# Two-layer conditioned trunk with feed-forward, state-space and attention sublayers

A Trainium2 kernel in Tile, and a series of changes to it. Each change is traced through the code, then its result is given.

The kernel runs six sublayers over 256 tokens of width 1024: in each of two layers a feed-forward block, a mixing block (state-space scan plus local attention) and a second feed-forward block. Weights stream over the SP queue into four `raw` slots, and `split_one` turns each half into a `hi` and a `lo` tile so that `mm3` forms a product from three matmuls. The residual stays feature-major in `xt`, modulation vectors come from `ada_unit` on VectorE, and rotation tables are computed by `table_side` in steps that `tick` interleaves with the feed-forward matmuls, then stored to the DRAM tiles `tabd`. Attention bias rows go from `emat` and `tbl` through PSUM and `v` to the DRAM tile `wd`, from which `load_bias` reads them. SP, Pool and Activation keep program order under `manual_schedule`, and Tile's tracked dependencies add every wait between engines and DMAs.

## The inputs

The reference program's inputs, by name, type and shape:

~~~text
x: float32 [1, 256, 1024]
c: float32 [1, 1024]
w_ada: float32 [2, 1024, 9216]
b_ada: float32 [2, 9216]
norm_ffn1: float32 [2, 1024]
w_ffn1_in: float32 [2, 1024, 5632]
w_ffn1_out: float32 [2, 2816, 1024]
norm_mix: float32 [2, 1024]
w_in: float32 [2, 1024, 7168]
rel_bias: float32 [32, 24]
lam_re: float32 [2, 32, 64]
lam_im: float32 [2, 32, 64]
log_dt: float32 [2, 32]
b_re: float32 [2, 32, 64, 16]
b_im: float32 [2, 32, 64, 16]
c_re: float32 [2, 32, 16, 64]
c_im: float32 [2, 32, 16, 64]
d_skip: float32 [2, 32, 16]
w_glu: float32 [2, 512, 2048]
w_attn_proj: float32 [2, 512, 1024]
w_out: float32 [2, 1024, 1024]
norm_ffn2: float32 [2, 1024]
w_ffn2_in: float32 [2, 1024, 5632]
w_ffn2_out: float32 [2, 2816, 1024]
final_norm: float32 [1024]
~~~

## The kernel

This version passes the check below. Parts that the changes do not touch are left out, as marked.

~~~python
import math
from contextlib import ExitStack
import numpy as np
import concourse.bass as bass
import concourse.tile as tile
from concourse import mybir
from concourse._compat import with_exitstack
F32 = mybir.dt.float32
F32R = mybir.dt.float32r
I32 = mybir.dt.int32
AF = mybir.ActivationFunctionType
ALU = mybir.AluOpType
E = mybir.EngineType
PSUM = bass.MemoryType.PSUM
DRAM = bass.MemoryType.DRAM
D = 1024
S = 256
L = 2
DFF = 2816
NH = 8
NG = 3
KC = D // 128
FC = DFF // 128
EPS = 1e-6
NEG = -1e30
GROUPS = ((128, 1), (512, 4), (2048, 16))
BLOCKS = ((0, -1), (0, 0), (1, 0), (2, 0), (0, 1))
NB = len(BLOCKS)
RAW = 4
NHB = 7
M0 = 6
X0 = 12, 19, 31, 37
def spread(nw, na):
    o = []
    for i in range(nw):
        o.append("w")
        o += ["a"] * ((i + 1) * na // nw - i * na // nw)
    return o
ADA_IN = (12, None, 12, 12, None, 4)
ADA_OUT = (2, None, 1, 6, None, 0)
ADA_MIX = (None, 10, None, None, 5, None)
BOOT = 8
GPS = 0
MIX0, MIXN = 16, 18
EARLY = 4
SOON = 100
J0 = 2, 0
J2 = 3, 1
NZ = 6
NATIVE = ()
UNITS = 33, 38, 33
def plan_units():
    kinds = []
    for sub in range(3 * L):
        if sub % 3 == 1:
            kinds += ["w"] * MIX0 + spread(MIXN, ADA_MIX[sub]) + ["w"] * (38 - MIX0 - MIXN)
        else:
            n = BOOT // 2 if sub == 0 else 6
            if sub == 0:
                kinds += ["w"] * n + ["a"] * 8
                n = EARLY
                kinds += ["w"] * n
                n += BOOT // 2
            else:
                kinds += ["w"] * n
            kinds += spread(22 - n, ADA_IN[sub]) + spread(8, ADA_OUT[sub]) + ["w"] * 3
    n = {"w": 0, "a": 0}
    order = []
    for k in kinds:
        order.append((k, n[k]))
        n[k] += 1
    return order, n["w"], n["a"]
def ada_chunks(gi):
    o = [(0, 0), (0, 1)] if gi == 0 else [((gi - 1) // 3, 3 * ((gi - 1) % 3) + 2)]
    if 0 < gi < 3 * L:
        o += [(gi // 3, 3 * (gi % 3)), (gi // 3, 3 * (gi % 3) + 1)]
    return o
def permutation():
    i = np.arange(S)
    return 2 * (i % 128) + i // 128
@with_exitstack
def trunk(ctx, tc, xT, cv, par, ssmp, cst, emat, tbl, wada, wpk, bmat, cmat, out):
    nc = tc.nc
    V, A, G, T, SY = nc.vector, nc.scalar, nc.gpsimd, nc.tensor, nc.sync
    order, NW, NA = plan_units()
    base = ctx.enter_context(tc.tile_pool(name="base", bufs=1))
    ring = ctx.enter_context(tc.tile_pool(name="ring", bufs=1))
    pp = ctx.enter_context(tc.tile_pool(name="pp", bufs=8, space=PSUM))
    dr = ctx.enter_context(tc.tile_pool(name="dr", bufs=1, space=DRAM))
    tmp = ctx.enter_context(tc.tile_pool(name="tmp", bufs=2))
    def bank(name):
        return pp.tile([128, 512], F32, tag="ps", name=name)
    pos = {u: i for i, u in enumerate(order)}
    first = [0]
    for sub in range(3 * L):
        first.append(first[-1] + UNITS[sub % 3])
    whole = [first[sub] + j for sub in NATIVE for j in range(2)]
    parts = [i for i in range(2 * NW) if i // 2 not in whole]
    state = {"dma": 0, "done": set(), "low": 0, "split": 0, "half": 0, "ada": 0, "gps": 0}
    raw = {}
    halves = {}
    def pump(lim=len(order)):
        while state["dma"] < lim and state["dma"] < state["low"] + RAW:
            kind, i = order[state["dma"]]
            t = ring.tile([128, 2048], F32, tag="raw", bufs=RAW, name="raw")
            SY.dma_start(out=t, in_=(wpk if kind == "w" else wada)[i])
            raw[(kind, i)] = t
            state["dma"] += 1
    def finish(u):
        state["done"].add(pos[u])
        while state["low"] in state["done"]:
            state["low"] += 1
        pump()
    def take_ada():
        while state["ada"] >= 8 and state["low"] < len(order) and order[state["low"]][0] == "a":
            ada_unit()
    def split_one(low=None):
        if state["split"] == len(parts):
            return
        if low is None:
            low = V
            if state["gps"]:
                low = G
                state["gps"] -= 1
        i = parts[state["split"]]
        u = ("w", i // 2)
        assert u in raw, (u, state["dma"], state["low"], order[state["low"]])
        src = raw[u][:, (i % 2) * 1024:(i % 2) * 1024 + 1024]
        if 3 <= i < BOOT:
            hi, lo = (boot.tile([128, 8, 128], F32R, name=f"w{n}{i}") for n in ("hi", "lo"))
        else:
            hi = ring.tile([128, 8, 128], F32R, tag="hi", bufs=NHB, name="whi")
            lo = ring.tile([128, 8, 128], F32R, tag="lo", bufs=NHB, name="wlo")
        A.copy(out=hi.rearrange("p a b -> p (a b)"), in_=src)
        low.tensor_sub(out=lo.rearrange("p a b -> p (a b)"), in0=src, in1=hi.rearrange("p a b -> p (a b)"))
        halves[state["split"]] = (hi, lo)
        state["split"] += 1
        if i % 2:
            finish(u)
            del raw[u]
            take_ada()
    def look():
        lim = min(state["half"] + NHB, len(parts))
        while state["split"] < lim and ("w", parts[state["split"]] // 2) in raw:
            split_one()
    def half(ahead=True):
        i = state["half"]
        if ahead:
            look()
        assert i in halves, (i, state["split"], state["dma"], state["low"], order[state["low"]])
        state["half"] += 1
        return halves.pop(i)
    def several(n):
        i = state["half"]
        state["half"] += n
        return [halves.pop(i + j) for j in range(n)]
    cur = [None, 0]
    def wtile():
        if cur[0] is None or cur[1] == 8:
            cur[0], cur[1] = half(), 0
        k = cur[1]
        cur[1] += 1
        return cur[0][0][:, k, :], cur[0][1][:, k, :]
    def mm3(ps, wh, wl, hh, hl, start, stop):
        T.matmul(ps, lhsT=wh, rhs=hl, start=start, stop=False)
        T.matmul(ps, lhsT=wh, rhs=hh, start=False, stop=False)
        T.matmul(ps, lhsT=wl, rhs=hh, start=False, stop=stop)
    cs = base.tile([128, 385], F32, name="cs")
    prm = base.tile([128, 208], F32, name="prm")
    cb = base.tile([128, D], F32, name="cb")
    xt = base.tile([128, KC, S], F32, name="xt")
    xs = [xt[:, k, :] for k in range(KC)]
    prep_ctx = ExitStack()
    prep = prep_ctx.enter_context(tc.tile_pool(name="prep", bufs=1))
    ssp = prep.tile([128, 96], F32, name="ssp")
    A.dma_start(out=cb[0:1], in_=cv)
    SY.dma_start(out=xt, in_=xT)
    pump(1)
    SY.dma_start(out=cs[:, 0:129], in_=cst[:, 0:129])
    pump()
    SY.dma_start(out=prm, in_=par)
    SY.dma_start(out=ssp, in_=ssmp)
    ident = cs[:, 0:128]
    ones = cs[:, 128:129]
    tvec = cs[:, 129:385]
    norms = [prm[:, 8 * i:8 * i + 8] for i in range(7)]
    bada = [prm[:, 56 + 72 * l:56 + 72 * l + 72] for l in range(L)]
    dskip = prm[:, 200:208]
    one = prep.tile([1, 128], F32, name="one")
    V.memset(one, 1.0)
    cpi = base.tile([128, 2], F32, name="cpi")
    for i, v in enumerate((-0.25, math.pi / 2)):
        V.memset(cpi[:, i:i + 1], v)
    mod = {}
    agrp = {"gi": 0, "c": 0, "m": None}
    def ada_unit():
        u = ("a", state["ada"])
        state["ada"] += 1
        w = raw.pop(u)
        gi = agrp["gi"]
        if agrp["c"] == 0:
            agrp["m"] = base.tile([128, 24], F32, name="mods", tag="mods", bufs=3)
        m = agrp["m"]
        for j in range(2):
            c = agrp["c"] if gi else 8 * j + agrp["c"] // 2
            wj = w[:, D * j:D * j + D]
            V.tensor_tensor_reduce(out=wj, in0=wj, in1=cb, scale=1.0, scalar=0.0, op0=ALU.mult, op1=ALU.add,
                                   accum_out=m[:, c:c + 1])
            agrp["c"] += 1
        finish(u)
        if gi == 0:
            if agrp["c"] == 16:
# ... lines 213 to 220 left out
    def scale_of(sc, norm):
        s = base.tile([128, 8], F32, name="nscale", tag="nscale", bufs=2)
        V.scalar_tensor_tensor(out=s, in0=sc, scalar=1.0, in1=norm, op0=ALU.add, op1=ALU.mult)
        return s
    MU, AD, SU = ALU.mult, ALU.add, ALU.subtract
    def ts(o, i, s1, op0, s2=None, op1=None):
        if op1 is None:
            V.tensor_scalar(out=o, in0=i, scalar1=s1, scalar2=None, op0=op0)
        else:
            V.tensor_scalar(out=o, in0=i, scalar1=s1, scalar2=s2, op0=op0, op1=op1)
    def tt(o, a, b, op):
        V.tensor_tensor(out=o, in0=a, in1=b, op=op)
    def stt(o, a, s, b, op0, op1):
        V.scalar_tensor_tensor(out=o, in0=a, scalar=s, in1=b, op0=op0, op1=op1)
    stat = {}
    def stat_sq(k):
        t = tmp.tile([128, S], F32, name="sq", tag="sqa" if k == 0 else "sh", bufs=1 if k == 0 else 3)
        A.activation(out=t, in_=xs[k], func=AF.Square)
        stat[k] = t
        if k == 0:
            stat["acc"] = t
    def stat_add(k):
        if k > 0:
            V.tensor_tensor(out=stat["acc"], in0=stat["acc"], in1=stat.pop(k), op=ALU.add)
    def soon(fn):
        def run(*args):
            with tc.high_priority(offset=SOON):
                return fn(*args)
        return run
    @soon
    def stat_mm(*more):
        accs = [stat["acc"], *more]
        stat["ps"] = bank("stat")
        for t in range(2):
            for n, acc in enumerate(accs):
                T.matmul(stat["ps"][:, t:t + 1], lhsT=acc[:, 128 * t:128 * t + 128], rhs=ones, start=n == 0,
                         stop=n == len(accs) - 1)
    @soon
    def rstd_start():
        ms, mh = (tmp.tile([128, 2], F32, name=n, tag=n, bufs=1) for n in ("ms", "mh"))
        i0 = tmp.tile([128, 2], I32, name="ri", tag="ri", bufs=1)
        ts(ms, stat["ps"][:, 0:2], 1.0 / D, MU, EPS, AD)
        ts(i0, ms.bitcast(I32), -0.5, MU, 1597463007.0, AD)
        ts(mh, ms, -0.5, MU)
        ys = [i0.bitcast(F32)[:, c:c + 1] for c in range(2)]
        for n in range(3):
            tn = [tmp.tile([128, 1], F32, name="rt", tag="rt", bufs=4) for c in range(2)]
            yn = [tmp.tile([128, 1], F32, name="rn", tag="rn", bufs=4) for c in range(2)]
            for c in range(2):
                stt(tn[c], ys[c], mh[:, c:c + 1], ys[c], MU, MU)
            for c in range(2):
                stt(yn[c], tn[c], 1.5, ys[c], AD, MU)
            ys = yn
        return ys
    @soon
    def rstd_spread(ys):
        ps = bank("rstd")
        for t in range(2):
            T.matmul(ps[:, 128 * t:128 * t + 128], lhsT=ys[t].to_broadcast([128, 128]), rhs=ident,
                     start=True, stop=True)
        return ps[:, :S]
    def split_act(src, hi, lo):
        A.copy(out=hi, in_=src)
        V.tensor_sub(out=lo, in0=src, in1=hi)
    def h_tiles(r, scale, shift, hh, hl):
        def first(k):
            t = tmp.tile([128, S], F32, name="hn", tag="sh", bufs=3)
            if k % 2:
                stt(t, xs[k], scale[:, k:k + 1], r, MU, MU)
            else:
                tt(t, xs[k], r, MU)
            return t
        t = first(0)
        for k in range(KC):
            hh.append(base.tile([128, S], F32R, name=f"hh{k}", tag=f"hh{k}"))
            hl.append(base.tile([128, S], F32R, name=f"hl{k}", tag=f"hl{k}"))
            b = shift[:, k:k + 1]
            if k % 2:
                A.activation(out=hh[k], in_=t, func=AF.Identity, bias=b)
            else:
                A.activation(out=t, in_=t, func=AF.Identity, scale=scale[:, k:k + 1], bias=b)
                A.copy(out=hh[k], in_=t)
            n = first(k + 1) if k + 1 < KC else None
            if k % 2:
                stt(hl[k], t, b, hh[k], AD, SU)
            else:
                tt(hl[k], t, hh[k], SU)
            t = n
            yield
    @soon
    def add_to_x(k, ps, gate):
        V.scalar_tensor_tensor(out=xs[k], in0=ps, scalar=gate[:, k:k + 1], in1=xs[k], op0=ALU.mult, op1=ALU.add)
    NLT = L * 16
    def small(name, n=NLT, dt=F32):
        return base.tile([128, n], dt, name=name)
    MAGIC = 12582912.0
    LN2H = float(np.float32(0.693359375))
    LN2L = math.log(2.0) - 0.693359375
    def gts(o, i, s1, op0, s2=None, op1=None):
        if op1 is None:
            G.tensor_scalar(out=o, in0=i, scalar1=s1, scalar2=None, op0=op0)
        else:
            G.tensor_scalar(out=o, in0=i, scalar1=s1, scalar2=s2, op0=op0, op1=op1)
    def gtt(o, a, b, op):
        G.tensor_tensor(out=o, in0=a, in1=b, op=op)
    def gstt(o, a, s, b, op0, op1):
        t = base.tile([128, NLT], F32, name="gst", tag="gst", bufs=2)
        gts(t, a, s, op0)
        gtt(o, t, b, op1)
    def emit_exp(o, x, pool):
        n = NLT
        k = pool.tile([128, n], F32, name="e0", tag="e0")
        r = pool.tile([128, n], F32, name="e1", tag="e1")
        p = pool.tile([128, n], F32, name="e2", tag="e2")
        ki = pool.tile([128, n], I32, name="e3", tag="e3")
        k2 = pool.tile([128, n], F32, name="e4", tag="e4")
# ... lines 337 to 357 left out
    def ssm_params(pool):
        lre, lim, ldt = ssp[:, 0:32], ssp[:, 32:64], ssp[:, 64:96]
        def tl(nm):
            return pool.tile([128, NLT], F32, name=nm, tag=nm)
# ... lines 362 to 373 left out
        def trunc(v, bits):
            m, e = math.frexp(v)
            return math.ldexp(math.floor(m * 2 ** bits) / 2 ** bits, e)
# ... lines 377 to 420 left out
    wd = dr.tile([NH, NB, 256], F32, name="wd")
    tabd = [[dr.tile([128, 2, S], F32, name=f"tab{l}_{s}") for s in range(16)] for l in range(L)]
    def table_side(l, pool):
        def turns(s):
            c = 16 * l + s
            p = pool.tile([128, S], F32, name="tp", tag="tp", bufs=3)
            q = pool.tile([128, S], F32, name="tq", tag="tq", bufs=2)
            b = pool.tile([128, S], F32, name="tr", tag="tr", bufs=1)
            A.activation(out=p, in_=tvec, func=AF.Copy, scale=fhi[:, c:c + 1])
            A.activation(out=q, in_=tvec, func=AF.Copy, scale=flo[:, c:c + 1])
            gts(b, p, -0.125, AD, MAGIC, AD)
            gts(b, b, MAGIC, SU)
            gtt(p, p, b, SU)
            gtt(p, p, q, AD)
            return p
        ns = {}
        for s in range(18):
            if s < 16:
                ns[s] = turns(s)
                yield
            if s >= 2:
                n = ns.pop(s - 2)
                tab = pool.tile([128, 2, S], F32, name="tb", tag="tb", bufs=2)
                A.activation(out=tab[:, 0], in_=n, func=AF.Abs)
                A.activation(out=tab[:, 1], in_=n, func=AF.Abs, bias=cpi[:, 0:1])
                A.activation(out=tab, in_=tab, func=AF.Sin, scale=-2.0 * math.pi, bias=cpi[:, 1:2])
                G.dma_start(out=tabd[l][s - 2], in_=tab)
                yield
    def gate_of(sub):
        g = base.tile([128, 8], F32, name="gate", tag="gate", bufs=2)
        ts(g, mod[sub + 1][:, 0:8], 0.5, MU)
        return g
    def pre_of(sub):
        m = mod[sub]
        return scale_of(m[:, 16:24], norms[sub]), m[:, 8:16]
    def make_next(sub, pool):
# ... lines 457 to 459 left out
        if sub in NATIVE:
            z = pool.tile([128, KC, S + 2], F32, name="z")
            A.copy(out=z[:, :, S:S + 2], in_=shift.unsqueeze(2).to_broadcast([128, KC, 2]))
            return scale, shift, z
        z = pool.tile([128, KC, 2, S + 2], F32R, name="z")
# ... lines 465 to 467 left out
        return scale, shift, z
    def z_act(k, nx):
        def scaled():
            if nx:
                o = nx[2][:, k, 0, :S] if len(nx[2].shape) == 4 else nx[2][:, k, :S]
                A.activation(out=o, in_=xs[k], func=AF.Copy, scale=nx[0][:, k:k + 1])
# ... lines 474 to 476 left out
        if k == KC - 1:
            scaled()
    def z_dve(k, nx):
        stat_add(k)
        if nx and len(nx[2].shape) == 4:
            stt(nx[2][:, k, 1, :S], xs[k], nx[0][:, k:k + 1], nx[2][:, k, 0, :S], MU, SU)
    @soon
    def after_x(k, nx):
        if k > 0:
            z_act(k - 1, nx)
        if k > 1:
            z_dve(k - 2, nx)
        if k == KC - 1:
            z_act(k, nx)
            z_dve(k - 1, nx)
            if nx:
                z_dve(k, nx)
            else:
                stat_mm(stat[k])
        if not nx:
            for j in [k - 1] * (k > 0) + [k] * (k == KC - 1):
                A.activation(out=xs[j], in_=xs[j], func=AF.Copy, scale=norms[6][:, j:j + 1])
    side = []
    def tick():
        while side:
            if side[0] is None:
                side.pop(0)
                break
            try:
                next(side[0])
                break
            except StopIteration:
                side.pop(0)
    def first_block(nx, sj, rj):
        scale, shift, z = nx
        look()
        hs = several(4)
        pss = [bank("b1") for _ in range(4)]
        def mm(j, w, k):
            mm3(pss[j][:, :S + 2], w[0][:, k, :], w[1][:, k, :], z[:, k, 0, :], z[:, k, 1, :], k == 0, k == KC - 1)
        hh, hl = [], []
        def steps(n, splits=0):
            for _ in range(n):
                next(ht, None)
            for _ in range(splits):
                split_one()
        for j in range(4):
            for k in range(5):
                mm(j, hs[j], k)
            if j == sj:
                stat_mm()
                ys = rstd_start()
        for j in range(4):
            for k in range(5, KC):
                mm(j, hs[j], k)
            if j == rj:
                rps = rstd_spread(ys)
                rs = tmp.tile([128, S], F32, name="rs", tag="sqa", bufs=1)
                A.copy(out=rs, in_=rps)
                ht = h_tiles(rs, scale, shift, hh, hl)
                steps(3, 1)
            if j == rj + 1:
                steps(3, 1)
        steps(KC)
        for j in range(4, NZ):
            pss.append(bank("b1"))
            w = several(1)[0]
            for k in range(KC):
                mm(j, w, k)
            if j == 4:
                state["gps"] = GPS
            split_one()
        return pss, rs, hh, hl
    def first_sublayer():
        params = ssm_params(prep)
        cps = [bank("c") for n in range(2)]
        for n in range(2):
            T.matmul(cps[n], lhsT=one[0:1], rhs=cb[0:1, 512 * n:512 * n + 512], start=True, stop=True)
        xr = boot.tile([128, KC, S], F32, name="xr")
        for k in range(KC):
            A.activation(out=xr[:, k, :], in_=xs[k], func=AF.Square)
            if k % 2:
                tt(xr[:, k, :], xr[:, k - 1, :], xr[:, k, :], AD)
            if k == 3 or k == 7:
                tt(xr[:, k, :], xr[:, k - 2, :], xr[:, k, :], AD)
        stat["acc"] = boot.tile([128, S], F32, name="sq")
        tt(stat["acc"], xr[:, 3, :], xr[:, 7, :], AD)
        stat_mm()
        split_one()
        split_one()
        eb = boot.tile([33, NB, 256], F32, name="eb")
        tb = boot.tile([33, 24], F32, name="tb")
        SY.dma_start(out=eb, in_=emat)
        SY.dma_start(out=tb, in_=tbl)
        ys = rstd_start()
        for n in range(2):
            A.activation(out=cb[:, 512 * n:512 * n + 512], in_=cps[n], func=AF.Silu)
        split_one()
        split_one()
        ps = rstd_spread(ys)
        r = boot.tile([128, S], F32, name="r0")
        A.copy(out=r, in_=ps)
        for k in range(4):
            gtt(xr[:, k, :], xs[k], r, MU)
        for k in range(4, KC):
            tt(xr[:, k, :], xs[k], r, MU)
            if k % 2:
                split_one()
        for i in range(6, BOOT):
            split_one()
        v = boot.tile([NH, NB, 256], F32, name="vsb")
        vps = [bank("vps") for _ in range(0, NB, 2)]
        for b, (g, d) in enumerate(BLOCKS):
            T.matmul(vps[b // 2][:NH, b % 2 * 256:b % 2 * 256 + 256], lhsT=tb[:, NH * g:NH * g + NH], rhs=eb[:, b, :],
                     start=True, stop=True)
        b1, sc, sh = (boot.tile([128, 8], F32, name=n) for n in ("b1", "sc", "sh"))
        stt(b1, bada[0][:, 8:16], 1.0, norms[0], AD, MU)
        hs = several(BOOT)
        pss = [bank("b1") for _ in range(BOOT)]
        hh, hl, late = [], [], []
        def low():
            if late:
                hl.append(base.tile([128, S], F32R, name=f"hl{len(hl)}", tag=f"hl{len(hl)}"))
                tt(hl[-1], late.pop(0), hh[len(hl) - 1], SU)
        def mms(k):
            for j in range(BOOT):
                T.matmul(pss[j][:, :S], lhsT=hs[j][0][:, k, :], rhs=hh[k], start=k == 0, stop=False)
                T.matmul(pss[j][:, :S], lhsT=hs[j][1][:, k, :], rhs=hh[k], start=False, stop=False)
            for j in range(BOOT):
                T.matmul(pss[j][:, :S], lhsT=hs[j][0][:, k, :], rhs=hl[k], start=False, stop=k == KC - 1)
        for k in range(KC):
            m = ada_unit()
            low()
            if k:
                mms(k - 1)
            A.activation(out=sc[:, k:k + 1], in_=m[:, 8 + k:9 + k], func=AF.Identity, scale=norms[0][:, k:k + 1],
                         bias=b1[:, k:k + 1])
            A.activation(out=sh[:, k:k + 1], in_=m[:, k:k + 1], func=AF.Identity, bias=bada[0][:, k:k + 1])
            t = boot.tile([128, S], F32, name="hb", tag="hb", bufs=2)
            a = base.tile([128, S], F32R, name=f"hh{k}", tag=f"hh{k}")
            A.activation(out=t, in_=xr[:, k, :], func=AF.Identity, scale=sc[:, k:k + 1], bias=sh[:, k:k + 1])
            A.copy(out=a, in_=t)
            hh.append(a)
            late.append(t)
            if k == 0:
                for b in range(0, NB, 2):
                    n = min(NB - b, 2)
                    A.copy(out=v[:, b:b + n, :], in_=vps[b // 2][:NH, :256 * n].rearrange("p (b c) -> p b c", c=256))
        low()
        for n in params:
            pass
        G.dma_start(out=wd, in_=v)
        SY.dma_start(out=cs[:, 129:385], in_=cst[:, 129:385])
        mms(KC - 1)
        split_one()
        split_one()
        return pss, hh, hl
    def backwards(t):
        e = t[:, 127:128]
        return bass.AP(tensor=e.tensor, offset=e.offset, ap=[list(e.ap[0]), [128, 2], [-1, 128]])
    def in_time(t):
        return t.rearrange("p (m k) -> p k m", k=2)
    def first_out(ps, rs):
        t = tmp.tile([128, S], F32, name="fo", tag="sh", bufs=3)
        b = tmp.tile([128, 1], F32, name="fb", tag="fb", bufs=4)
        tt(t, ps[:, :S], rs, MU)
        V.tensor_copy(out=b, in_=ps[:, S:S + 1])
        return t, b
    boot_ctx = ExitStack()
    boot = boot_ctx.enter_context(tc.tile_pool(name="boot", bufs=1))
    def ffn_sub(sub, nx, close):
        if nx is None:
            with tc.manual_schedule():
                pss, hh, hl = first_sublayer()
            rs = None
        else:
            with tc.manual_schedule(engines={E.PE}):
                pss, rs, hh, hl = first_block(nx, *(J2 if sub % 3 == 2 else J0))
        close()
        fctx = ExitStack()
        fp = fctx.enter_context(tc.tile_pool(name=f"ffn{sub}", bufs=1, reuse_waits="tile"))
        if sub in (0, 2):
            side.extend([None] * (21 if sub == 0 else 8) + [table_side(sub // 2, fp)])
        ah, al = [], []
        def flat(t):
            return t.rearrange("p a b -> p (a b)")
        def column(q, j, ahead):
            if pss:
                return pss.pop(0), rs is not None
            ps = bank("pc") if q is None else q
            wh, wl = half(ahead)
            for k in range(KC):
                mm3(ps[:, j * S:j * S + S], wh[:, k, :], wl[:, k, :], hh[k], hl[k], k == 0, k == KC - 1)
            return ps[:, j * S:j * S + S], False
        for p in range(FC // 2):
            sl = fp.tile([128, 2, S], F32, name="sl", tag="sl", bufs=2)
            mu = fp.tile([128, 2, S], F32, name="mu", tag="mu", bufs=2)
            a = fp.tile([128, 2, S], F32R, name=f"ah{p}")
            b = fp.tile([128, 2, S], F32R, name=f"al{p}")
            for g in range(2):
                q = None if len(pss) > 1 else bank("pc")
                whole = not pss
                for j in range(2):
                    ps, rough = column(q, j, p < FC // 2 - 1 or g == 0)
                    if rough:
                        t, c = first_out(ps, rs)
                        if g == 0:
                            A.activation(out=sl[:, j], in_=t, func=AF.Silu, bias=c)
                        else:
                            stt(mu[:, j], t, c, sl[:, j], AD, MU)
                    elif not whole:
                        if g == 0:
                            A.activation(out=sl[:, j], in_=ps[:, :S], func=AF.Silu)
                        else:
                            V.tensor_mul(out=mu[:, j], in0=sl[:, j], in1=ps[:, :S])
                if whole:
                    if g == 0:
                        A.activation(out=flat(sl), in_=q, func=AF.Silu)
                    else:
                        V.tensor_mul(out=flat(mu), in0=flat(sl), in1=q)
                tick()
# ... lines 698 to 701 left out
        gate = gate_of(sub)
        nxt = make_next(sub + 1, fp)
        for d in range(KC):
            ps = bank("fo")
            for k in range(FC):
                wh, wl = wtile()
                mm3(ps[:, :S], wh, wl, ah[k], al[k], k == 0, k == FC - 1)
                if k % 6 == 5:
                    tick()
            add_to_x(d, ps[:, :S], gate)
            after_x(d, nxt)
        while side:
            tick()
        return nxt, fctx.close
    def mix_sub(sub, l, nx, close):
        with tc.manual_schedule(engines={E.PE}):
            pss, rs, hh, hl = first_block(nx, *(J2 if sub % 3 == 2 else J0))
        close()
        mctx = ExitStack()
        mp = mctx.enter_context(tc.tile_pool(name=f"mix{sub}", bufs=1, reuse_waits="tile"))
        if 1:
            sctx = ExitStack()
            sp = sctx.enter_context(tc.tile_pool(name=f"ssm{sub}", bufs=1, reuse_waits="tile"))
            bT = sp.tile([128, 1024], F32, name="bT", tag="pq", bufs=1)
            bh, bl = (sp.tile([128, 2, 4, 128], F32R, name=n) for n in ("bh", "bl"))
            G.dma_start(out=bT, in_=bmat[l].rearrange("p a b c -> p (a b c)"))
            split_act(bT, bh.rearrange("p a b c -> p (a b c)"), bl.rearrange("p a b c -> p (a b c)"))
            tabs, bts = {}, {}
            def load_tab(s):
                tabs[s] = sp.tile([128, 2, S], F32, name="tab", tag="tab", bufs=3)
                G.dma_start(out=tabs[s], in_=tabd[l][s])
            def load_bias(p):
                bts[p] = mp.tile([128, 2, 128 * NB], F32, name="bt", tag="bt", bufs=1)
                row = wd[2 * p, 0:1, :]
                G.dma_start(out=bts[p].rearrange("p a (b c) -> p (a b) c", c=128),
                            in_=bass.AP(tensor=row.tensor, offset=row.offset, ap=[[1, 128], [256, 2 * NB], [1, 128]]))
            for s in range(3):
                load_tab(s)
            load_bias(0)
            cT = sp.tile([128, 2, 16, 16], F32, name="cT", tag="xs", bufs=2)
            ct = sp.tile([128, 2, 16, 16], F32, name="ct", tag="xs", bufs=2)
            cw = sp.tile([128, 2, 16, 32], F32, name="cw")
            G.dma_start(out=cT, in_=cmat[l])
            G.memset(cw, 0.0)
            frb = fre[:, 16 * l:16 * l + 16].unsqueeze(2).to_broadcast([128, 16, 16])
            fib = fim[:, 16 * l:16 * l + 16].unsqueeze(2).to_broadcast([128, 16, 16])
            def ctt(o, a, b, op):
                V.tensor_tensor(out=o, in0=a, in1=b, op=op)
# ... lines 750 to 761 left out
            for j in range(4):
                t, c = first_out(pss.pop(0), rs)
                a = sp.tile([128, S], F32R, name="uh", tag="uh", bufs=4)
                b = sp.tile([128, S], F32R, name="ul", tag="ul", bufs=4)
# ... lines 766 to 772 left out
            def at(slot, fn, *args):
                ev.setdefault(slot, []).append((fn, args))
            def tock():
                for fn, args in ev.pop(now[0], ()):
                    fn(*args)
                now[0] += 1
            prods, yps, bus, yys = {}, {}, {}, {}
            def ssm_in(s):
                q, jj = divmod(s, 4)
                ps = bank("bu")
                r = slice(32 * jj, 32 * jj + 32)
                for i in range(2):
                    for n, (w, u) in enumerate(((bh, ul), (bh, uh), (bl, uh))):
                        T.matmul(ps[:, i * S:i * S + S], lhsT=w[r, i, q, :], rhs=u[q][r], start=n == 0, stop=n == 2,
                                 tile_position=(32 * jj, 0))
                bus[s] = ps
            def ssm_turn(s):
                tab = tabs[s]
                pv = bus.pop(s).rearrange("p (i t) -> p i t", i=2)
                pq = sp.tile([128, 2, 2, S], F32, name="pq", tag="pq", bufs=1)
# ... lines 793 to 798 left out
            def ssm_scan(s):
# ... lines 800 to 805 left out
                x = sp.tile([128, 2, S], F32, name="xs", tag="xs", bufs=2)
# ... lines 807 to 811 left out
            def ssm_out(s):
                q, jj = divmod(s, 4)
                if jj == 1:
                    yps[q] = bank("yps")
                for i in range(2):
                    for j2 in (jj - 1, jj):
                        T.matmul(yps[q][32 * j2:32 * j2 + 32, :S], lhsT=cw[:, i, 4 * q + j2, :],
                                 rhs=prods[4 * q + j2][:, i], start=i == 0, stop=i == 1,
                                 tile_position=(0, 32 * j2))
            def ssm_skip(q):
                yys[q] = tmp.tile([128, S], F32, name="yy", tag="sqa", bufs=1)
                d = dskip[:, 4 * l + q:4 * l + q + 1]
                stt(yys[q], uh[q], d, yps.pop(q)[:, :S], MU, AD)
                stt(yys[q], ul[q], d, yys[q], MU, AD)
            def ssm_gelu(q):
                g = yys[q]
                A.activation(out=g, in_=g, func=AF.Gelu_apprx_tanh)
                yh.append(sp.tile([128, S], F32R, name="yh", tag="uh", bufs=4))
                A.copy(out=yh[q].rearrange("p (k m) -> p k m", k=2), in_=in_time(g))
            def ssm_low(q):
                yl.append(sp.tile([128, S], F32R, name="yl", tag="ul", bufs=4))
                V.tensor_tensor(out=yl[q].rearrange("p (k m) -> p k m", k=2), in0=in_time(yys.pop(q)),
                                in1=yh[q].rearrange("p (k m) -> p k m", k=2), op=SU)
            oh = mp.tile([128, 4, S], F32R, name="oh")
            ol = mp.tile([128, 4, S], F32R, name="ol")
            qk, vv, po, pr, pts, dgs = {}, {}, {}, {}, {}, []
            KTS = (((0, 1), (0, 0), (1, 0), (2, 0)), ((0, 1), (1, 1), (2, 1), (0, 0)))
            def att_s(p, qt):
                t = qk[p]
                pr[p, qt] = [bank("lg") for j in range(2)]
                for n, (g, kt) in enumerate(KTS[qt]):
                    for j in range(2):
                        T.matmul(pr[p, qt][j][:, 128 * n:128 * n + 128],
                                 lhsT=t[64 * j:64 * j + 64, g, 128 * qt:128 * qt + 128],
                                 rhs=t[64 * j:64 * j + 64, 3 + g, 128 * kt:128 * kt + 128],
                                 start=True, stop=True, tile_position=(64 * j, 0))
            def att_max(p, qt, j):
                bt = bts[p]
                lg = mp.tile([128, 512], F32, name="lg", tag="lg", bufs=4)
                st = mp.tile([128, 4], F32, name="st", tag="st", bufs=4)
# ... lines 852 to 857 left out
            def att_exp(p, qt):
                for lg, st in pr[p, qt]:
                    A.activation(out=lg, in_=lg, func=AF.Exp, bias=st[:, 1:2], accum_out=st[:, 2:3])
            def att_norm(p, qt):
                for lg, st in pr[p, qt]:
                    V.reciprocal(out=st[:, 3:4], in_=st[:, 2:3])
                    A.activation(out=lg, in_=lg, func=AF.Copy, scale=st[:, 3:4])
            def att_t(p, qt):
                pts[p, qt] = []
                for lg, st in pr.pop((p, qt)):
                    pt = bank("pt")
                    for n in range(4):
                        T.transpose(pt[:, 128 * n:128 * n + 128], lg[:, 128 * n:128 * n + 128], ident)
                    pts[p, qt].append(pt)
            def att_ev(p, qt):
                o = []
                for pt in pts[p, qt]:
                    ptb = mp.tile([128, 512], F32, name="ptb", tag="ptb", bufs=2)
                    A.copy(out=ptb, in_=pt)
                    o.append(ptb)
                pts[p, qt] = o
# ... lines 879 to 890 left out
            def att_out(p):
                split_act(backwards(po.pop(p)), oh[:, p, :].rearrange("p (k m) -> p k m", k=2),
                          ol[:, p, :].rearrange("p (k m) -> p k m", k=2))
# ... lines 894 to 915 left out
            def v_quad(b):
                t = mp.tile([128, 3, 2, 256], F32, name="vt", tag="vt", bufs=2)
# ... lines 918 to 933 left out
            def qk_pair(p):
                t = mp.tile([128, 6, S], F32, name="qk", tag="qk", bufs=2)
# ... lines 936 to 960 left out
            for i in range(3):
                big = mp.tile([128, 3, 512], F32, name="thb", tag="qk" if i else "vt", bufs=2)
# ... lines 963 to 983 left out
            for dp in range(4):
# ... lines 985 to 991 left out
                tb = mp.tile([128, 512], F32, name="tb", tag="lg", bufs=4)
# ... lines 993 to 996 left out
                for j in range(2):
                    k = 2 * dp + j
                    a = base.tile([128, S], F32R, name=f"hh{k}", tag=f"hh{k}")
                    b = base.tile([128, S], F32R, name=f"hl{k}", tag=f"hl{k}")
# ... lines 1001 to 1006 left out
            nxt = make_next(sub + 1, mctx.enter_context(tc.tile_pool(name=f"z{sub}", bufs=1, reuse_waits="tile")))
# ... lines 1008 to 1029 left out
            def close():
                done()
                prep_ctx.close()
# ... lines 1033 to 1039 left out
def tiles(w):
    k, n = w.shape
    return w.reshape(k // 128, 128, n // 128, 128).transpose(0, 2, 1, 3)
def pack_layer(l, a):
    seq = []
    def cols(t, n):
        seq.append(t[:, n])
    def ffn(w_in, w_out):
        t = tiles(w_in)
        for p in range(FC // 2):
            for half in range(2):
                for j in range(2):
                    cols(t, half * FC + 2 * p + j)
        t = tiles(w_out)
        for d in range(KC):
            cols(t, d)
# ... lines 1056 to 1059 left out
    def vq(b):
        for g in range(NG):
            n = 24 + 4 * g + 2 * b
            seq.append(t[:, n:n + 2].reshape(16, 128, 128))
    def qkp(p):
        for i in range(2):
            for g in range(NG):
                cols(t, 12 * i + 4 * g + p)
# ... lines 1068 to 1090 left out
def t5_bucket(dist):
    max_exact = 16
    d = np.maximum(dist, max_exact).astype(np.float32)
    large = max_exact + (np.log(d / max_exact) / np.log(2048 / max_exact) * (32 - max_exact)).astype(np.int32)
    large = np.minimum(large, 31)
    return np.where(dist < max_exact, dist, large).astype(np.int32)
def layouts(a):
    f = np.float32
    perm = permutation()
    xT = a["x"][0][perm].T.reshape(KC, 128, S).transpose(1, 0, 2)
    par = np.zeros((128, 208), f)
    nm = [a["norm_ffn1"], a["norm_mix"], a["norm_ffn2"]]
    for s in range(6):
        par[:, 8 * s:8 * s + 8] = nm[s % 3][s // 3].reshape(8, 128).T
    par[:, 48:56] = a["final_norm"].reshape(8, 128).T
    for l in range(L):
        par[:, 56 + 72 * l:56 + 72 * l + 72] = a["b_ada"][l].reshape(72, 128).T
    for l in range(L):
        par[:, 200 + 4 * l:204 + 4 * l] = a["d_skip"][l].reshape(4, 128).T
    ssmp = np.zeros((128, 96), f)
    for l in range(L):
        for i, v in enumerate((a["lam_re"][l], a["lam_im"][l], np.repeat(a["log_dt"][l][:, None], 64, axis=1))):
            ssmp[:, 32 * i + 16 * l:32 * i + 16 * l + 16] = v.reshape(16, 128).T
    cst = np.ones((128, 385), f)
    cst[:, 0:128] = np.eye(128)
    cst[:, 129:385] = np.arange(S)
    emat = np.zeros((33, NB, 256), f)
    for b, (g, odd) in enumerate(BLOCKS):
        w, d = GROUPS[g]
        for n in range(256):
            delta = 254 - 2 * n + odd
            if delta >= 0 and delta % d == 0 and delta <= w:
                emat[int(t5_bucket(np.array(delta))), b, n] = 1.0
            else:
                emat[32, b, n] = NEG
    tbl = np.concatenate([a["rel_bias"], np.ones((1, 24), f)], axis=0)
    t = a["w_ada"][0][:, :2 * D].T.reshape(2, 8, 128, 1024).transpose(1, 2, 0, 3)
    wada = [t[:, :, ::1].reshape(8, 128, 2048)]
    for gi in range(1, 3 * L + 1):
        for l, j in ada_chunks(gi):
            w = a["w_ada"][l][:, 1024 * j:1024 * j + 1024].T.reshape(4, 2, 128, 1024).transpose(0, 2, 1, 3)
            wada.append(w.reshape(4, 128, 2048))
    wada = np.concatenate(wada, axis=0)
    wp = np.concatenate([pack_layer(l, a) for l in range(L)], axis=0)
    wpk = wp.reshape(-1, 16, 128, 128).transpose(0, 2, 1, 3).reshape(-1, 128, 2048)
    bmat = np.zeros((L, 128, 2, 4, 128), f)
    cmat = np.zeros((L, 128, 2, 16, 16), f)
    for l in range(L):
        for i, (b, c) in enumerate(((a["b_re"], a["c_re"]), (a["b_im"], a["c_im"]))):
            for g in range(32):
                q, r = divmod(g, 8)
                gl = g % 2
                bmat[l, 16 * r:16 * r + 16, i, q, 64 * gl:64 * gl + 64] = b[l, g].T
                cmat[l, 64 * gl:64 * gl + 64, i, g // 2] = c[l, g].T
    return dict(xT=xT, cv=a["c"], par=par, ssmp=ssmp, cst=cst, emat=emat, tbl=tbl, wada=wada, wpk=wpk, bmat=bmat, cmat=cmat)
def kernel(**inputs):
    import concourse.bacc as bacc
    from concourse.bass_utils import run_bass_kernel_spmd
    a = {k: np.asarray(v) for k, v in inputs.items()}
    lay = layouts(a)
    nc = bacc.Bacc("TRN2", target_bir_lowering=False, num_devices=1)
    arrays, args = {}, []
    for name, v in lay.items():
        v = np.ascontiguousarray(v)
        arrays[name] = v
        args.append(nc.dram_tensor(name, v.shape, mybir.dt.from_np(v.dtype), kind="ExternalInput").ap())
    args.append(nc.dram_tensor("out", (128, KC, S), F32, kind="ExternalOutput").ap())
    with tile.TileContext(nc, schedule_with_timeline_sim=True) as tc:
        with tc.manual_schedule(engines={E.SP, E.Pool, E.Activation}):
            trunk(tc, *args)
    r = run_bass_kernel_spmd(nc, [arrays], core_ids=[0])
    o = r.results[0]["out"]
    y = o.transpose(1, 0, 2).reshape(D, S).T
    res = np.empty((1, S, D), np.float32)
    res[0, permutation()] = y
    return res
~~~

## The check

Each version is built for the chip and then run in the instruction-level simulator with its race detector on. The run must end, and the outputs must be finite and agree with the reference within bounds. A version can fail by a data race (a PSUM bank conflict among them), a semaphore race, a deadlock, NaN or inf, wrong values, a read of memory that it has not written, or a refusal by the build. The simulator fills memory that was never written with NaN and refuses most reads of bytes that still belong to an earlier tile. Tile gives a tile its slot at its first write; tiles of one tag take their slots in the order in which the code first writes them, while other ready work may be reordered; a deadlock over slots is found when the kernel is built.

## Change 1, to the kernel above

This one passes the check and is taken as given; a later change starts from it.

~~~diff
--- before.py
+++ after.py
@@ -546,6 +546,33 @@
             if j == 4:
                 state["gps"] = GPS
             split_one()
+        return pss, rs, hh, hl
+    def first_block_whole(nx, sub):
+        scale, shift, z = nx
+        us = [("w", first[sub] + j) for j in range(2)]
+        ws = [raw.pop(u).rearrange("p (a b) -> p a b", b=128) for u in us]
+        look()
+        pss = [bank("b1") for _ in range(4)]
+        def mms(ks):
+            for j in range(4):
+                for k in ks:
+                    T.matmul(pss[j][:, :S + 2], lhsT=ws[j // 2][:, 8 * (j % 2) + k, :], rhs=z[:, k, :],
+                             start=k == 0, stop=k == KC - 1)
+                if ks[0] == 0 and j == 1:
+                    stat_mm()
+                    stat["ys"] = rstd_start()
+                if ks[0] > 0 and j % 2:
+                    finish(us[j // 2])
+                    take_ada()
+        mms(range(5))
+        rps = rstd_spread(stat["ys"])
+        rs = tmp.tile([128, S], F32, name="rs", tag="sqa", bufs=1)
+        A.copy(out=rs, in_=rps)
+        hh, hl = [], []
+        for k in h_tiles(rs, scale, shift, hh, hl):
+            pass
+        mms(range(5, KC))
+        look()
         return pss, rs, hh, hl
     def first_sublayer():
         params = ssm_params(prep)
~~~

## Change 2, to the kernel above

~~~diff
--- before.py
+++ after.py
@@ -79,7 +79,7 @@
     i = np.arange(S)
     return 2 * (i % 128) + i // 128
 @with_exitstack
-def trunk(ctx, tc, xT, cv, par, ssmp, cst, emat, tbl, wada, wpk, bmat, cmat, out):
+def trunk(ctx, tc, xT, xtok, cv, par, ssmp, cst, emat, tbl, wada, wpk, bmat, cmat, out):
     nc = tc.nc
     V, A, G, T, SY = nc.vector, nc.scalar, nc.gpsimd, nc.tensor, nc.sync
     order, NW, NA = plan_units()
@@ -172,14 +172,22 @@
     xs = [xt[:, k, :] for k in range(KC)]
     prep_ctx = ExitStack()
     prep = prep_ctx.enter_context(tc.tile_pool(name="prep", bufs=1))
+    boot_ctx = ExitStack()
+    boot = boot_ctx.enter_context(tc.tile_pool(name="boot", bufs=1))
     ssp = prep.tile([128, 96], F32, name="ssp")
     A.dma_start(out=cb[0:1], in_=cv)
-    SY.dma_start(out=xt, in_=xT)
+    xk = boot.tile([128, 2, D], F32, name="xk")
+    for t in range(2):
+        SY.dma_start(out=xk[:, t], in_=xtok[:, t])
+    eb = boot.tile([33, NB, 256], F32, name="eb")
+    tb = boot.tile([33, 24], F32, name="tb")
+    SY.dma_start(out=cs[:, 0:129], in_=cst[:, 0:129])
+    SY.dma_start(out=eb, in_=emat)
+    SY.dma_start(out=tb, in_=tbl)
     pump(1)
-    SY.dma_start(out=cs[:, 0:129], in_=cst[:, 0:129])
-    pump()
     SY.dma_start(out=prm, in_=par)
     SY.dma_start(out=ssp, in_=ssmp)
+    pump()
     ident = cs[:, 0:128]
     ones = cs[:, 128:129]
     tvec = cs[:, 129:385]
@@ -256,10 +264,10 @@
                 T.matmul(stat["ps"][:, t:t + 1], lhsT=acc[:, 128 * t:128 * t + 128], rhs=ones, start=n == 0,
                          stop=n == len(accs) - 1)
     @soon
-    def rstd_start():
+    def rstd_start(sums=None):
         ms, mh = (tmp.tile([128, 2], F32, name=n, tag=n, bufs=1) for n in ("ms", "mh"))
         i0 = tmp.tile([128, 2], I32, name="ri", tag="ri", bufs=1)
-        ts(ms, stat["ps"][:, 0:2], 1.0 / D, MU, EPS, AD)
+        ts(ms, stat["ps"][:, 0:2] if sums is None else sums, 1.0 / D, MU, EPS, AD)
         ts(i0, ms.bitcast(I32), -0.5, MU, 1597463007.0, AD)
         ts(mh, ms, -0.5, MU)
         ys = [i0.bitcast(F32)[:, c:c + 1] for c in range(2)]
@@ -549,46 +557,37 @@
         return pss, rs, hh, hl
     def first_sublayer():
         params = ssm_params(prep)
+        next(params)
         cps = [bank("c") for n in range(2)]
         for n in range(2):
             T.matmul(cps[n], lhsT=one[0:1], rhs=cb[0:1, 512 * n:512 * n + 512], start=True, stop=True)
-        xr = boot.tile([128, KC, S], F32, name="xr")
-        for k in range(KC):
-            A.activation(out=xr[:, k, :], in_=xs[k], func=AF.Square)
-            if k % 2:
-                tt(xr[:, k, :], xr[:, k - 1, :], xr[:, k, :], AD)
-            if k == 3 or k == 7:
-                tt(xr[:, k, :], xr[:, k - 2, :], xr[:, k, :], AD)
-        stat["acc"] = boot.tile([128, S], F32, name="sq")
-        tt(stat["acc"], xr[:, 3, :], xr[:, 7, :], AD)
-        stat_mm()
-        split_one()
-        split_one()
-        eb = boot.tile([33, NB, 256], F32, name="eb")
-        tb = boot.tile([33, 24], F32, name="tb")
-        SY.dma_start(out=eb, in_=emat)
-        SY.dma_start(out=tb, in_=tbl)
-        ys = rstd_start()
         for n in range(2):
             A.activation(out=cb[:, 512 * n:512 * n + 512], in_=cps[n], func=AF.Silu)
-        split_one()
-        split_one()
-        ps = rstd_spread(ys)
-        r = boot.tile([128, S], F32, name="r0")
-        A.copy(out=r, in_=ps)
-        for k in range(4):
-            gtt(xr[:, k, :], xs[k], r, MU)
-        for k in range(4, KC):
-            tt(xr[:, k, :], xs[k], r, MU)
-            if k % 2:
-                split_one()
-        for i in range(6, BOOT):
-            split_one()
-        v = boot.tile([NH, NB, 256], F32, name="vsb")
         vps = [bank("vps") for _ in range(0, NB, 2)]
         for b, (g, d) in enumerate(BLOCKS):
             T.matmul(vps[b // 2][:NH, b % 2 * 256:b % 2 * 256 + 256], lhsT=tb[:, NH * g:NH * g + NH], rhs=eb[:, b, :],
                      start=True, stop=True)
+        sums = boot.tile([128, 2], F32, name="sums")
+        for t in range(2):
+            A.activation(out=xt[:, 4 * t:4 * t + 4, :].rearrange("p a b -> p (a b)"), in_=xk[:, t], func=AF.Square,
+                         accum_out=sums[:, t:t + 1])
+        ys = rstd_start(sums)
+        dg = boot.tile([128, 2, 128], F32, name="dg")
+        for t in range(2):
+            ts(dg[:, t], ident, ys[t], MU)
+        xr = boot.tile([128, KC, S], F32, name="xr")
+        split_one()
+        split_one()
+        for k in range(0, KC, 2):
+            ps = bank("xr")
+            for j in range(2):
+                for t in range(2):
+                    T.matmul(ps[:, S * j + 128 * t:S * j + 128 * t + 128], lhsT=xk[:, t, 128 * (k + j):128 * (k + j) + 128],
+                             rhs=dg[:, t], start=True, stop=True)
+            A.copy(out=xr[:, k:k + 2, :].rearrange("p a b -> p (a b)"), in_=ps)
+        for i in range(2, BOOT):
+            split_one(G if i == 5 else None)
+        v = boot.tile([NH, NB, 256], F32, name="vsb")
         b1, sc, sh = (boot.tile([128, 8], F32, name=n) for n in ("b1", "sc", "sh"))
         stt(b1, bada[0][:, 8:16], 1.0, norms[0], AD, MU)
         hs = several(BOOT)
@@ -627,6 +626,7 @@
             pass
         G.dma_start(out=wd, in_=v)
         SY.dma_start(out=cs[:, 129:385], in_=cst[:, 129:385])
+        SY.dma_start(out=xt, in_=xT)
         mms(KC - 1)
         split_one()
         split_one()
@@ -642,8 +642,6 @@
         tt(t, ps[:, :S], rs, MU)
         V.tensor_copy(out=b, in_=ps[:, S:S + 1])
         return t, b
-    boot_ctx = ExitStack()
-    boot = boot_ctx.enter_context(tc.tile_pool(name="boot", bufs=1))
     def ffn_sub(sub, nx, close):
         if nx is None:
             with tc.manual_schedule():
@@ -706,7 +704,7 @@
             for k in range(FC):
                 wh, wl = wtile()
                 mm3(ps[:, :S], wh, wl, ah[k], al[k], k == 0, k == FC - 1)
-                if k % 6 == 5:
+                if k % 8 == 7:
                     tick()
             add_to_x(d, ps[:, :S], gate)
             after_x(d, nxt)
@@ -1098,6 +1096,7 @@
     f = np.float32
     perm = permutation()
     xT = a["x"][0][perm].T.reshape(KC, 128, S).transpose(1, 0, 2)
+    xtok = a["x"][0][perm].reshape(2, 128, D).transpose(1, 0, 2)
     par = np.zeros((128, 208), f)
     nm = [a["norm_ffn1"], a["norm_mix"], a["norm_ffn2"]]
     for s in range(6):
@@ -1142,7 +1141,7 @@
                 gl = g % 2
                 bmat[l, 16 * r:16 * r + 16, i, q, 64 * gl:64 * gl + 64] = b[l, g].T
                 cmat[l, 64 * gl:64 * gl + 64, i, g // 2] = c[l, g].T
-    return dict(xT=xT, cv=a["c"], par=par, ssmp=ssmp, cst=cst, emat=emat, tbl=tbl, wada=wada, wpk=wpk, bmat=bmat, cmat=cmat)
+    return dict(xT=xT, xtok=xtok, cv=a["c"], par=par, ssmp=ssmp, cst=cst, emat=emat, tbl=tbl, wada=wada, wpk=wpk, bmat=bmat, cmat=cmat)
 def kernel(**inputs):
     import concourse.bacc as bacc
     from concourse.bass_utils import run_bass_kernel_spmd
~~~

The change loads `x` token-major into `xk`, forms the scaled `xr` by matmuls against `dg`, uses `xt` as scratch for squares until `xT` is loaded, and thins the output-loop ticks. Two things are to be checked: whether the late load of `xT` into `xt` follows the squares and precedes every read of `xs`, and whether the `ps` banks for `cps`, `vps`, `xr` and `pss` free in the order needed.

The two `AF.Square` activations write `xt[:, 4 * t:4 * t + 4, :]`, rows 0 to 7 in all, as scratch, and their row sums land in `sums`. The lines of `first_sublayer` that read `xs` are gone: `xr` is `xk` times the diagonal `dg`, which gives x times `ys[t]` at [feature, token]. `SY.dma_start(out=xt, in_=xT)` is traced after the squares and overlaps their bytes, so it waits for them. `add_to_x` and `after_x`, traced after `first_sublayer` returns, wait for that load.

Pool `pp` has 8 slots. `cps` takes 2, `vps` 3 and the `xr` loop 4; the nine fit because both `cps` banks are released by the Silu activations earlier on ACT. The 8 `pss` banks are first written in `mms(0)`, called at k = 1. By then ACT's program holds the 4 copies into `xr` and, at `k == 0`, the copies of `vps` into `v`. None of them waits on `pss`, so all 8 banks come free.

Ticks are 33 + 16 = 49; after 21 `None` entries, 28 of 32 table steps run there, and `while side:` runs 4.

Verdict: it passes the check.

Result: the version passed the check.

## Change 3, on top of change 1

~~~diff
--- before.py
+++ after.py
@@ -678,12 +678,12 @@
             rs = None
         else:
             with tc.manual_schedule(engines={E.PE}):
-                pss, rs, hh, hl = first_block(nx, *(J2 if sub % 3 == 2 else J0))
+                pss, rs, hh, hl = first_block_whole(nx, sub) if sub in NATIVE else first_block(nx, *(J2 if sub % 3 == 2 else J0))
         close()
         fctx = ExitStack()
         fp = fctx.enter_context(tc.tile_pool(name=f"ffn{sub}", bufs=1, reuse_waits="tile"))
         if sub in (0, 2):
-            side.extend([None] * (21 if sub == 0 else 8) + [table_side(sub // 2, fp)])
+            side.extend([None] * (12 if sub == 0 else 8) + [table_side(sub // 2, fp)])
         ah, al = [], []
         def flat(t):
             return t.rearrange("p a b -> p (a b)")
@@ -733,7 +733,7 @@
             for k in range(FC):
                 wh, wl = wtile()
                 mm3(ps[:, :S], wh, wl, ah[k], al[k], k == 0, k == FC - 1)
-                if k % 6 == 5:
+                if k % 8 == 7:
                     tick()
             add_to_x(d, ps[:, :S], gate)
             after_x(d, nxt)
@@ -742,7 +742,7 @@
         return nxt, fctx.close
     def mix_sub(sub, l, nx, close):
         with tc.manual_schedule(engines={E.PE}):
-            pss, rs, hh, hl = first_block(nx, *(J2 if sub % 3 == 2 else J0))
+            pss, rs, hh, hl = first_block_whole(nx, sub) if sub in NATIVE else first_block(nx, *(J2 if sub % 3 == 2 else J0))
         close()
         mctx = ExitStack()
         mp = mctx.enter_context(tc.tile_pool(name=f"mix{sub}", bufs=1, reuse_waits="tile"))
~~~

The change selects `first_block_whole` for sublayers listed in `NATIVE`, shortens the wait before `table_side(0)` from 21 to 12 ticks, and ticks every eighth `k` in the output loop. Two things are to be checked: whether `tvec`, `fhi` and `flo` are written before the earlier `table_side(0)` reads them, and whether every `tabd` tile is stored before `load_tab` reads it.

`NATIVE = ()`, so both new conditional expressions still call `first_block`. `tvec` is `cs[:, 129:385]`, loaded by SP inside `first_sublayer`, and `for n in params:` there runs `ssm_params` to its end. `side.extend` is traced after that function has returned, so no number of `None` entries can put a step of `table_side(0)` ahead of those writers, and its ACT reads wait for them. The raw loads queued before the `cs` load cannot block it: `pump` stays below `state["low"] + RAW`, so the readers of every slot it reuses are already traced.

`table_side` has 32 yields, 16 after `turns(s)` and 16 after a store to `tabd`. Sublayer 0 has 11 × 3 = 33 ticks, then 8 × 2 = 16 at k = 7 and 15. Of these 49, 12 take `None` and the next 32 run all the steps, so none is left for `while side:` before the return. Sublayer 2 has 49 − 8 = 41 ticks left for the 32 steps and drains none. All 16 stores of a layer are thus traced before `load_tab`, and each load waits for its tile's store to complete.

Verdict: it passes the check.

Result: the version passed the check.

## Change 4, on top of change 2

~~~diff
--- before.py
+++ after.py
@@ -624,7 +624,6 @@
         low()
         for n in params:
             pass
-        G.dma_start(out=wd, in_=v)
         SY.dma_start(out=cs[:, 129:385], in_=cst[:, 129:385])
         SY.dma_start(out=xt, in_=xT)
         mms(KC - 1)
@@ -654,7 +653,7 @@
         fctx = ExitStack()
         fp = fctx.enter_context(tc.tile_pool(name=f"ffn{sub}", bufs=1, reuse_waits="tile"))
         if sub in (0, 2):
-            side.extend([None] * (21 if sub == 0 else 8) + [table_side(sub // 2, fp)])
+            side.extend([None] * (12 if sub == 0 else 8) + [table_side(sub // 2, fp)])
         ah, al = [], []
         def flat(t):
             return t.rearrange("p a b -> p (a b)")
~~~

The change removes the store of `v` into `wd` from `first_sublayer` and shortens the wait before `table_side(0)` from 21 ticks to 12. Two things are to be checked: whether every byte of `wd` that `load_bias` reads has been written by then, and whether the earlier start of `table_side(0)` still finds `tvec`, `fhi` and `flo` written.

The bias products go from PSUM into `v` by `A.copy(out=v[:, b:b + n, :]`, traced at `k == 0`. In the version it starts from, `G.dma_start(out=wd, in_=v)` carried them to DRAM, and no other printed line writes `wd`. With it deleted, `v` has no reader left and `wd` has no writer. In sublayer 1, `mix_sub` calls `load_bias(0)`, whose DMA reads from `wd[2 * p, 0:1, :]` with steps 1, 256 and 1 and counts 128, 10 and 128. The highest offset is 127 + 2304 + 127 = 2558, so the read lies within the 2560 elements of heads 0 and 1, all of them unwritten.

With 12 `None` entries, `table_side(0)` takes its first step at tick 13 of `ffn_sub`. The load of `cs[:, 129:385]` and the loop `for n in params:` are both traced earlier, inside `first_sublayer`, so `tvec`, `fhi` and `flo` have their writers ahead of that step. The second place holds.

The failure is therefore at `wd`: the first bias load fetches only the NaN fill, with no write in the program to wait for.

Verdict: it produces NaN or inf.

Result: the version produced NaN or inf.

~~~text
NonfiniteError: wd_112 has 163840 nan elements, 100%
~~~
